# A change to a kernel

A Trainium2 kernel in Tile for eight cores. Each change is traced through the code before it is run; then its result is given, and at the end why.

## The inputs

From the reference program:

~~~python
D_MODEL = 1024
BATCH = 1
SEQ = 512
DEPTH = 1
HEAD_DIM = 64
RWKV_WIDTH = D_MODEL // 2
MOBA_WIDTH = D_MODEL - RWKV_WIDTH
RWKV_HEADS = RWKV_WIDTH // HEAD_DIM
MOBA_HEADS = MOBA_WIDTH // HEAD_DIM
DECAY_RANK = 32
AAA_RANK = 32
GATE_RANK = 96
GN_EPS = 64e-5
L2_EPS = 1e-12
MOBA_BLOCK = 256
MOBA_TOPK = 3
Q_CHUNK = 128
N_GROUPS = 4
EXPERTS_PER_GROUP = 8
D_EXPERT = 256
EXPERT_TOPK = 2
LN_EPS = 1e-5
DEEPNORM_ALPHA = float((2 * DEPTH) ** 0.25)
DEEPNORM_BETA = float((8 * DEPTH) ** -0.25)
NEG_INF = -1e30
RWKV_SPLITS = (RWKV_WIDTH, RWKV_WIDTH, RWKV_WIDTH, DECAY_RANK, AAA_RANK, GATE_RANK)
MOBA_SPLITS = (MOBA_WIDTH, MOBA_WIDTH, MOBA_WIDTH)
RWKV_COLS = sum(RWKV_SPLITS)
IN_COLS = RWKV_COLS + sum(MOBA_SPLITS)
kernel_name = "rwkv7_moba_hier_moe_deepnorm"
_drawn_inputs = setup_float32
def setup_float32(seed: int = 0) -> dict:
    key = jax.random.key(0)
    ks = jax.random.split(key, 32)
    f32 = jnp.float32
    D = D_MODEL
    nrm = lambda k, shape, s: jax.random.normal(k, shape, f32) * s
    return {
        "x": nrm(ks[0], (BATCH, SEQ, D), 1.0),
        "w_in": nrm(ks[1], (D, IN_COLS), D ** -0.5),
        "mu_shift": jax.random.uniform(ks[2], (RWKV_COLS,), f32),
        "w0": nrm(ks[3], (RWKV_WIDTH,), 0.5),
        "w_lora_up": nrm(ks[4], (DECAY_RANK, RWKV_WIDTH), 0.1 * DECAY_RANK ** -0.5),
        "a0": nrm(ks[5], (RWKV_WIDTH,), 0.1),
        "a_lora_up": nrm(ks[6], (AAA_RANK, RWKV_WIDTH), 0.1 * AAA_RANK ** -0.5),
        "g_lora_up": nrm(ks[7], (GATE_RANK, RWKV_WIDTH), GATE_RANK ** -0.5),
        "k_k": 0.85 + nrm(ks[8], (RWKV_WIDTH,), 0.05),
        "k_a": 1.0 + nrm(ks[9], (RWKV_WIDTH,), 0.05),
        "r_k": nrm(ks[10], (RWKV_HEADS, HEAD_DIM), 0.1),
        "gn_w": 1.0 + nrm(ks[11], (RWKV_WIDTH,), 0.01),
        "gn_b": nrm(ks[12], (RWKV_WIDTH,), 0.01),
        "w_out": nrm(ks[13], (D, D), DEEPNORM_BETA * D ** -0.5),
        "ln1_g": 1.0 + nrm(ks[14], (D,), 0.01),
        "ln1_b": nrm(ks[15], (D,), 0.01),
        "w_group": nrm(ks[16], (D, N_GROUPS), D ** -0.5),
        "b_group": nrm(ks[17], (N_GROUPS,), 0.01),
        "w_expert": nrm(ks[18], (D, N_GROUPS * EXPERTS_PER_GROUP), D ** -0.5),
        "b_expert": nrm(ks[19], (N_GROUPS * EXPERTS_PER_GROUP,), 0.01),
        "w1_exp": nrm(ks[20], (N_GROUPS, EXPERTS_PER_GROUP, D, D_EXPERT), D ** -0.5),
        "w3_exp": nrm(ks[21], (N_GROUPS, EXPERTS_PER_GROUP, D, D_EXPERT), D ** -0.5),
        "w2_exp": nrm(ks[22], (N_GROUPS, EXPERTS_PER_GROUP, D_EXPERT, D), DEEPNORM_BETA * D_EXPERT ** -0.5),
        "ln2_g": 1.0 + nrm(ks[23], (D,), 0.01),
        "ln2_b": nrm(ks[24], (D,), 0.01),
    }
def setup_float32(seed=0):
    import zlib
    import numpy as np
    out = dict(_drawn_inputs(seed))
    spreads = {}
    factors = {'w_lora_up': 8.0,
     'a0': 3.434,
     'a_lora_up': 4.569,
     'k_k': 8.0,
     'k_a': 3.345,
     'gn_w': 8.0,
     'gn_b': 8.0,
     'ln1_g': 3.723,
     'ln1_b': 3.895,
     'b_group': 8.0,
     'b_expert': 6.824,
     'ln2_g': 5.815,
     'ln2_b': 5.697}
    for name, (base, spread) in spreads.items():
        noise = np.random.default_rng([zlib.crc32(name.encode()), seed]).standard_normal(out[name].shape)
        drawn = base * np.exp(spread * noise) if base else spread * noise
        out[name] = __import__('jax').numpy.asarray(drawn.astype(out[name].dtype))
    for name, factor in factors.items():
        out[name] = (out[name] * factor).astype(out[name].dtype)
    return out
def setup_inputs():
    return {k: jnp.asarray(v).astype(jnp.bfloat16) for k, v in setup_float32(0).items()}
~~~

## The kernel

This version passes the check below.

~~~python
import contextlib
import math
import ml_dtypes
import numpy as np
import concourse.bass as bass
import concourse.tile as tile
from concourse import mybir
F32 = mybir.dt.float32
BF = mybir.dt.bfloat16
ACT = mybir.ActivationFunctionType
ALU = mybir.AluOpType
AX = mybir.AxisListType
GROUPS = [list(range(8))]
ALPHA = float(2 ** 0.25)
CDEC = 0.5 * math.exp(-0.5)
CAP = 64
def input_shard_spec():
    ax = ("core_a", "core_b", "hbm")
    return {
        "w0": (ax,), "a0": (ax,), "k_k": (ax,), "k_a": (ax,),
        "gn_w": (ax,), "gn_b": (ax,), "r_k": (ax, None),
        "w_lora_up": (None, ax), "a_lora_up": (None, ax), "g_lora_up": (None, ax),
        "w1_exp": (("core_a", "core_b"), "hbm", None, None),
        "w3_exp": (("core_a", "core_b"), "hbm", None, None),
        "w2_exp": (("core_a", "core_b"), "hbm", None, None),
    }
def _consts():
    p = np.arange(128)
    q64 = p % 64
    c64 = np.arange(64)
    e = {}
    e["id"] = np.eye(128)
    e["id2"] = q64[:, None] == c64[None]
    e["ones"] = np.ones((128, 64))
    f = {}
    f["j1"] = 0.5 * (q64[:, None] == q64[None])
    f["pa"] = ALPHA * np.eye(128)
    b = {}
    b["mle"] = q64[:, None] <= c64[None]
    b["mlt"] = q64[:, None] < c64[None]
    b["mL"] = q64[:, None] > c64[None]
    rs = np.ones((128, 4, 64))
    rs[:, :, 0] = 0
    b["rst"] = rs.reshape(128, 256)
    b["cm"] = np.where(p[None] > p[:, None], -1e30, 0.0)
    b["su"] = p[:, None] < p[None]
    b["on"] = np.ones((128, 128))
    d = np.zeros((128, 2, 32))
    for h in range(2):
        d[:, h, h * 16:(h + 1) * 16] = (p % 16)[:, None] == np.arange(16)[None]
    b["dl"] = d.reshape(128, 64)
    al, ad = ALPHA, np.zeros((128, 3, 128))
    for m in range(3):
        w = float(np.float32(al).astype(ml_dtypes.bfloat16))
        ad[:, m] = w * np.eye(128)
        al -= w
    b["ad"] = ad.reshape(128, 384)
    t = np.arange(512)
    hi, lo = (t // 16) * 16, t % 16
    ka = np.zeros((8, 4, 512))
    for h in range(8):
        sl = 2.0 ** (-(h + 1))
        ka[h] = np.stack([sl * hi, sl * lo, sl * np.ones(512), sl * np.ones(512)])
    qa = np.stack([np.ones(512), np.ones(512), -hi, -lo])
    def pack(d, dt):
        off, arrs, o = {}, [], 0
        for k, v in d.items():
            v = np.asarray(v, np.float32)
            off[k] = (o, v.shape[1])
            o += v.shape[1]
            arrs.append(v)
        return np.concatenate(arrs, 1).astype(dt), off
    fa, fo = pack(f, np.float32)
    ea, eo = pack(e, np.float32)
    ba, bo = pack(b, ml_dtypes.bfloat16)
    return fa, fo, ea, eo, ba, bo, ka.astype(ml_dtypes.bfloat16), qa.astype(ml_dtypes.bfloat16)
def kernel(tc: tile.TileContext, ins: dict, outs: list) -> None:
    nc = tc.nc
    x = ins["x"][0]
    w_in = ins["w_in"]
    out = outs[0][0]
    fa, fo, ea, eo, ba, bo, ka, qa = _consts()
    idd = nc.inline_tensor(np.eye(128).astype(ml_dtypes.bfloat16), name="id_tab")
    io = np.broadcast_to(np.arange(1, CAP + 1)[None, :, None], (128, CAP, 16)).reshape(128, CAP * 16)
    iod = nc.inline_tensor(io.astype(ml_dtypes.bfloat16), name="io_tab")
    ced = nc.inline_tensor(ea, name="ce_tab")
    cfd = nc.inline_tensor(fa, name="cf_tab")
    cbd = nc.inline_tensor(ba, name="cb_tab")
    kad = nc.inline_tensor(ka, name="ka_tab")
    qad = nc.inline_tensor(qa, name="qa_tab")
    mm = nc.tensor.matmul
    V, S, G = nc.vector, nc.scalar, nc.gpsimd
    with tc.sbuf_pool(name="sp", bufs=1) as sp, contextlib.ExitStack() as es:
        ph1 = tc.sbuf_pool(name="sb1", bufs=1)
        sb = ph1.__enter__()
        pools = [tc.psum_pool(name="psa", bufs=3), tc.psum_pool(name="psb", bufs=2), tc.psum_pool(name="pse", bufs=2), tc.psum_pool(name="psc", bufs=1)]
        pa_, pb_, pe_, pc_ = [p.__enter__() for p in pools]
        def mkps(pool, nm):
            return lambda shape=(128, 512), dt=F32: pool.tile(list(shape), dt, name=nm, tag=nm)
        ps, psf, psq, pst = mkps(pa_, "ps"), mkps(pb_, "pf"), mkps(pe_, "pq"), mkps(pc_, "pt")
        pid = nc.sync.partition_id()
        XS = sb.tile([128, 4, 1024], BF, name="XS")
        xT = sb.tile([128, 8, 576], BF, name="xT")
        xoT = sb.tile([128, 8, 65], BF, name="xoT")
        IDB = sp.tile([128, 128], BF, name="IDB")
        CB = sp.tile([128, ba.shape[1]], BF, name="CB")
        IO = sp.tile([128, CAP * 16], BF, name="IO")
        CE = sp.tile([128, ea.shape[1]], F32, name="CE")
        CF = sp.tile([128, fa.shape[1]], F32, name="CF")
        W = sb.tile([128, 8, 544], BF, name="W")
        cb = lambda k: CB[:, bo[k][0]:bo[k][0] + bo[k][1]]
        cf = lambda k: CF[:, fo[k][0]:fo[k][0] + fo[k][1]]
        ce = lambda k: CE[:, eo[k][0]:eo[k][0] + eo[k][1]]
        idb = IDB[:]
        wv = w_in.rearrange("(k p) c -> p k c", p=128)
        xv = x.rearrange("(i p) c -> p i c", p=128)
        mu = ins["mu_shift"]
        PV = sb.tile([32, 128], BF, name="PV")
        J_WA, J_R, J_K, J_V, J_W0, J_A0, J_KK, J_KA, _ = range(9)
        V.memset(PV[:], 0.0)
        wu = sb.tile([128, 512], BF, name="wu")
        V.memset(wu[:], 0.0)
        wa = sb.tile([1, 8], F32, name="wa")
        V.memset(wa[:], 0.0)
        WLb = sb.tile([64, 64], BF, name="WLb")
        PV2 = sb.tile([32, 128], BF, name="PV2")
        V.memset(PV2[:], 0.0)
        for i in range(4):
            nc.sync.dma_start(out=XS[:, i, :], in_=xv[:, i, :])
        nc.sync.dma_start(out=W[:, :, 0:64], in_=wv[:, :, 1536:1600])
        S.dma_start(out=IDB[:], in_=idd[:, :])
        S.dma_start(out=PV[6:7, 0:64], in_=ins["k_k"][:].unsqueeze(0))
        S.dma_start(out=PV[7:8, 0:64], in_=ins["k_a"][:].unsqueeze(0))
        S.activation(wa[:], wa[:], ACT.Exp)
        WL = sb.tile([128, 64], F32, name="WL")
        WG = sb.tile([96, 64], F32, name="WG")
        Ka = sb.tile([68, 512], BF, name="Ka")
        Qa = sb.tile([68, 512], BF, name="Qa")
        GNW = sb.tile([128, 64], F32, name="GNW")
        GNB = sb.tile([128, 64], F32, name="GNB")
        XO = sp.tile([128, 512], BF, name="XO")
        WO = sp.tile([128, 8, 1024], BF, name="WO")
        LNB = sp.tile([128, 4, 512], BF, name="LNB")
        LG = sp.tile([16, 128], BF, name="LG")
        GBT = sp.tile([128, 16], F32, name="GBT")
        WR = sp.tile([128, 8, 36], F32, name="WR")
        BR = sp.tile([1, 36], F32, name="BR")
        W1 = [sp.tile([128, 8, 256], BF, name=f"W1_{e}") for e in range(4)]
        W3 = [sp.tile([128, 8, 256], BF, name=f"W3_{e}") for e in range(4)]
        W2 = [sp.tile([128, 2, 1024], BF, name=f"W2_{e}") for e in range(4)]
        def small_loads():
            G.dma_start(out=PV[0:1, 0:64], in_=mu[1536:1600].unsqueeze(0))
            for r, nme in ((4, "w0"), (5, "a0")):
                G.dma_start(out=PV[r:r + 1, 0:64], in_=ins[nme][:].unsqueeze(0))
            G.dma_start(out=WLb[0:32, :], in_=ins["w_lora_up"][:, :])
            G.dma_start(out=WLb[32:64, :], in_=ins["a_lora_up"][:, :])
            G.dma_start(out=PV2[0:1, 0:64], in_=ins["r_k"][:, :])
            G.dma_start(out=PV2[1:2, 0:96], in_=mu[1600:1696].unsqueeze(0))
            G.dma_start(out=WG[:], in_=ins["g_lora_up"][:, :])
            G.dma_start(out=GNW[:], in_=ins["gn_w"][:].partition_broadcast(128))
            G.dma_start(out=GNB[:], in_=ins["gn_b"][:].partition_broadcast(128))
        def router_loads():
            G.dma_start(out=WR[:, :, 0:4], in_=ins["w_group"].rearrange("(k p) c -> p k c", p=128))
            G.dma_start(out=WR[:, :, 4:36], in_=ins["w_expert"].rearrange("(k p) c -> p k c", p=128))
            G.dma_start(out=BR[:, 0:4], in_=ins["b_group"][:].unsqueeze(0))
            G.dma_start(out=BR[:, 4:36], in_=ins["b_expert"][:].unsqueeze(0))
        nc.sync.dma_start(out=PV[1:4, 0:64], in_=mu[0:1536].rearrange("(a b) -> a b", a=3)[:, bass.ds(pid * 64, 64)])
        nc.sync.dma_start(out=W[:, :, 160:224], in_=wv[:, :, bass.ds(pid * 64 + 512, 64)])
        nc.sync.dma_start(out=W[:, :, 224:288], in_=wv[:, :, bass.ds(pid * 64, 64)])
        nc.sync.dma_start(out=W[:, :, 288:352], in_=wv[:, :, bass.ds(pid * 64 + 1024, 64)])
        nc.sync.dma_start(out=CE[:], in_=ced[:, :])
        nc.sync.dma_start(out=CB[:], in_=cbd[:, :])
        for h in range(2):
            nc.sync.dma_start(out=XO[h * 64:(h + 1) * 64, :], in_=x[bass.ds(pid * 64, 64), h * 512:(h + 1) * 512])
        for j in range(3):
            if j == 2:
                nc.sync.dma_start(out=W[:, :, 64:160], in_=wv[:, :, 1600:1696])
            nc.sync.dma_start(out=W[:, :, 352 + j * 64:416 + j * 64], in_=wv[:, :, bass.ds(pid * 64 + 1696 + 512 * j, 64)])
        for j, nme in enumerate(("ln1_g", "ln1_b")):
            nc.sync.dma_start(out=LG[j * 8:(j + 1) * 8, :], in_=ins[nme].rearrange("(k p) -> k p", p=128))
        nc.sync.dma_start(out=Qa[64:68, :], in_=qad[:, :])
        nc.sync.dma_start(out=Ka[64:68, :], in_=kad[bass.ds(pid, 1), :, :].rearrange("o r c -> (o r) c"))
        def mid_loads():
            nc.sync.dma_start(out=CF[:], in_=cfd[:, :])
            nc.sync.dma_start(out=IO[:], in_=iod[:, :])
            wov = ins["w_out"].rearrange("(b r p) n -> b p r n", b=2, p=64)
            for b in range(2):
                nc.sync.dma_start(out=WO[b * 64:(b + 1) * 64, :, :], in_=wov[b])
            for j, nme in enumerate(("ln1_g", "ln1_b", "ln2_g", "ln2_b")):
                for h in range(2):
                    nc.sync.dma_start(out=LNB[h * 64:(h + 1) * 64, j, :], in_=ins[nme][h * 512:(h + 1) * 512].partition_broadcast(64))
            for e in range(4):
                nc.sync.dma_start(out=W1[e][:], in_=ins["w1_exp"][0, e].rearrange("(k p) f -> p k f", p=128))
                nc.sync.dma_start(out=W3[e][:], in_=ins["w3_exp"][0, e].rearrange("(k p) f -> p k f", p=128))
        def late_loads():
            for e in range(4):
                nc.sync.dma_start(out=W2[e][:], in_=ins["w2_exp"][0, e].rearrange("(k p) d -> p k d", p=128))
        Yr = sp.tile([128, 8, 2, 64], BF, name="Yr")
        HG = [sp.tile([128, 8, 256], BF, name=f"HG{j}") for j in range(2)]
        GR = sp.tile([128, 4, 4], F32, name="GR")
        PR = [sp.tile([128, 4, 2, 256], BF, name=f"PR{j}") for j in range(2)]
        OG = [sp.tile([128, 8, 256], BF, name=f"OG{j}") for j in range(2)]
        GDR = sp.tile([96, 8, 64], F32, name="GDR")
        Yrf = Yr[:].rearrange("p s b c -> p s (b c)")
        PRf = [t[:].rearrange("p i h c -> p (i h c)") for t in PR]
        cc = es.enter_context(tc.collective(
            replica_groups=GROUPS, sems=9,
            shared_outs=[Yrf, HG[0][:], HG[1][:], GR[:], PRf[0], PRf[1], OG[0][:], OG[1][:], GDR[:]]))
        def send(k, dst, src, **kw):
            inc = cc.remote_dma_broadcast_einops(dst, src, remote_sem=cc.sems[k], **kw)
            cc.wait_inc(cc.sems[k], inc, acquire=[dst])
        Yh = sp.tile([128, 8, 2, 64], BF, name="Yh")
        halves = [slice(0, 64), slice(64, 128)]
        HP = [(i, a) for i in range(4) for a in range(2)]
        ENG = mybir.EngineType
        ms1 = tc.manual_schedule(engines={ENG.PE, ENG.Activation, ENG.DVE, ENG.Pool})
        ms1.__enter__()
        DP = sb.tile([128, 4, 65], F32, name="DP")
        mh = sp.tile([128, 4], F32, name="mh")
        V.memset(xT[:, :, 0:1], 0.0)
        V.memset(DP[:, :, 0:1], 1.0)
        V.memset(mh[:], -0.5)
        zb = sp.tile([128, 512], BF, name="zb")
        G.memset(zb[:], 0.0)
        G.memset(Yh[64:128, :, 1, :], 0.0)
        pw = ps()
        for _ in range(9):
            mm(pw[:], wu[:, 0:128], wu[:], start=True, stop=True)
        small_loads()
        for i in range(4):
            tp = ps((128, 5, 128), BF)
            tq = (psq, psf)[i % 2]((128, 3, 128), BF)
            for k in range(8):
                nc.tensor.transpose(tp[:, k, :] if k < 5 else tq[:, k - 5, :], XS[:, i, k * 128:(k + 1) * 128], idb)
            V.tensor_copy(xT[:, 0:5, 1 + i * 128:129 + i * 128], tp[:])
            S.copy(xT[:, 5:8, 1 + i * 128:129 + i * 128], tq[:])
        nc.sync.dma_start(out=xoT[:], in_=xT[:, :, bass.ds(pid * 64, 65)])
        mid_loads()
        def par_proj(c0):
            t = ps((128, 4, 65))
            for k in range(8):
                for a in range(2):
                    rhs = xT[:, k, a * 64:a * 64 + 512].rearrange("p (i c) -> p i c", c=128)[:, :, 0:65]
                    mm(t[a * 64:(a + 1) * 64, :, :], W[:, k, c0:c0 + 64], rhs, start=(k == 0), stop=(k == 7))
            return t
        def mix_a(p, j, name):
            t = sb.tile([128, 4, 64], F32, name=name)
            S.activation(t[:], p[:, :, 1:65], ACT.Identity, scale=col(OM, j))
            return t
        def mix_b(t, p, j):
            V.scalar_tensor_tensor(t[:], p[:, :, 0:64], col(PT, j), t[:], op0=ALU.mult, op1=ALU.add)
        col = lambda t, j, n=128: t[0:n, j:j + 1]
        PT = sb.tile([128, 32], F32, name="PT")
        OM = sb.tile([128, 32], F32, name="OM")
        PH = sb.tile([128, 32], F32, name="PH")
        OH = sb.tile([128, 32], F32, name="OH")
        V.tensor_copy(PV[0:8, 64:128], PV[0:8, 0:64])
        pt = psf((128, 32), BF)
        nc.tensor.transpose(pt[:], PV[:], idb[0:32, 0:32])
        V.tensor_copy(PT[:], pt[:])
        V.tensor_scalar(OM[:], PT[:], -1.0, 1.0, op0=ALU.mult, op1=ALU.add)
        V.tensor_scalar(PH[:], PT[:], 0.5, None, op0=ALU.mult)
        V.tensor_scalar(OH[:], PT[:], -0.5, 1.0, op0=ALU.mult, op1=ALU.add)
        for a in range(2):
            V.tensor_copy(WL[halves[a], :], WLb[:])
        pA = par_proj(0)
        pk = par_proj(160)
        LA = mix_a(pA, J_WA, "LA")
        mix_b(LA, pA, J_WA)
        LT = sb.tile([128, 4, 64], F32, name="LT")
        S.activation(LT[:], LA[:], ACT.Tanh)
        pr = par_proj(224)
        kx = mix_a(pk, J_K, "kx")
        mix_b(kx, pk, J_K)
        za = [psf((128, 4, 64)), psf((128, 4, 64))]
        for q in range(2):
            for a in range(2):
                qs = slice(a * 64 + q * 32, a * 64 + q * 32 + 32)
                mm(za[q][halves[a], :, :], WL[qs, :], (LT, LA)[q][qs, :, :], start=True, stop=True,
                   tile_position=(a * 64 + q * 32, a * 64))
        pv = par_proj(288)
        tz = sb.tile([128, 256], F32, name="tz")
        ta = sb.tile([128, 4, 64], F32, name="ta")
        S.activation(tz[:], za[0][:], ACT.Tanh, bias=col(PH, J_W0), scale=0.5)
        V.tensor_scalar(tz[:], tz[:], 1.0, None, op0=ALU.add)
        sq = sb.tile([128, 4, 64], F32, name="sq")
        S.activation(sq[:], kx[:], ACT.Square, scale=col(PT, J_KK))
        S.activation(ta[:], za[1][:], ACT.Tanh, bias=col(PH, J_A0), scale=0.5)
        Lc = sb.tile([128, 256], F32, name="Lc")
        V.tensor_tensor_scan(Lc[:], cb("rst"), tz[:], 0.0, op0=ALU.mult, op1=ALU.add)
        na = sb.tile([128, 4, 64], F32, name="na")
        kt = sb.tile([128, 4, 64], F32, name="kt")
        bb = sb.tile([128, 4, 64], F32, name="bb")
        KP = sb.tile([128, 4, 64], F32, name="KP")
        G.tensor_scalar(na[:], ta[:], -0.5, -0.5, op0=ALU.mult, op1=ALU.add)
        G.tensor_tensor(bb[:], kx[:], na[:], op=ALU.mult)
        G.tensor_scalar(kt[:], ta[:], col(PH, J_KA), col(OH, J_KA), op0=ALU.mult, op1=ALU.add)
        G.tensor_tensor(KP[:], kx[:], kt[:], op=ALU.mult)
        GA = sb.tile([128, 4, 64], F32, name="GA")
        GB = sb.tile([128, 4, 64], F32, name="GB")
        rk = sb.tile([128, 4, 64], F32, name="rk")
        bs = sb.tile([128, 4], F32, name="bs")
        PT2 = sb.tile([128, 2], F32, name="PT2")
        OM2 = sb.tile([128, 1], F32, name="OM2")
        Vm = sb.tile([128, 4, 64], BF, name="Vm")
        VV = sb.tile([128, 4, 64], F32, name="VV")
        t_ = {}
        def qk_mm(h):
            if h == 0:
                t_["c"] = psq()
            for k in (2 * h, 2 * h + 1):
                mm(t_["c"][:], W[:, k, 352:480], xT[:, k, 1:513], start=(k == 0), stop=(k == 7))
        def qk_ev():
            S.activation(Qa[0:64, :], t_["c"][0:64, :], ACT.Copy, scale=0.125)
            S.copy(Ka[0:64, :], t_["c"][64:128, :])
        def vm_mm(h):
            if h == 0:
                t_["vm"] = psq((128, 4, 64))
            for i in (h,):
                for k in range(8):
                    mm(t_["vm"][:, i, :], xT[:, k, 1 + i * 128:129 + i * 128], W[:, k, 480:544], start=(k == 0), stop=(k == 7))
        def vm_ev():
            S.copy(Vm[:], t_["vm"][:])
        GDo = sp.tile([96, 64], F32, name="GDo")
        def gd_mm():
            p = psf((96, 65))
            for k in range(8):
                mm(p[:], W[:, k, 64:160], xoT[:, k, :], start=(k == 0), stop=(k == 7))
            S.activation(GDo[:], p[:, 1:65], ACT.Identity, scale=OM2[0:96, :])
            V.scalar_tensor_tensor(GDo[:], p[:, 0:64], PT2[0:96, 1:2], GDo[:], op0=ALU.mult, op1=ALU.add)
            S.activation(GDo[:], GDo[:], ACT.Tanh, scale=0.5)
            G.tensor_scalar(GDo[:], GDo[:], 0.5, 0.5, op0=ALU.mult, op1=ALU.add)
            send(8, GDR[:], GDo[:], repeat="R p c -> S p R c")
        def par2():
            V.tensor_copy(PV2[0:1, 64:128], PV2[0:1, 0:64])
            p = psf((128, 32), BF)
            nc.tensor.transpose(p[:], PV2[:], idb[0:32, 0:32])
            V.tensor_copy(PT2[:], p[:, 0:2])
            V.tensor_scalar(OM2[:], PT2[:, 1:2], -1.0, 1.0, op0=ALU.mult, op1=ALU.add)
        def par3():
            p = psf((128, 16), BF)
            nc.tensor.transpose(p[:], LG[:], idb[0:16, 0:16])
            V.tensor_copy(GBT[:], p[:])
        def score(i):
            n = (i + 1) * 128
            sc = t_["sc", i] = psq()
            mm(sc[:, 0:n], Qa[:, i * 128:(i + 1) * 128], Ka[:, 0:n], start=True, stop=False)
            mm(sc[:, i * 128:n], idb, cb("cm"), start=False, stop=True)
        def rmax(i):
            n = (i + 1) * 128
            mx = t_["mx", i] = sb.tile([128, 1], F32, name=f"mx{i}")
            V.reduce_max(mx[:], t_["sc", i][:, 0:n], axis=AX.X)
            V.tensor_scalar(mx[:], mx[:], -1.0, None, op0=ALU.mult)
        def expo(i):
            n = (i + 1) * 128
            Pp = t_["P", i] = sb.tile([128, 512], BF, name=f"Pp{i}")
            sm = t_["sm", i] = sb.tile([128, 1], F32, name=f"sm{i}")
            S.activation(Pp[:, 0:n], t_["sc", i][:, 0:n], ACT.Exp, bias=t_["mx", i][:], accum_out=sm[:])
        def rscale(i):
            n = (i + 1) * 128
            Pp, sm = t_["P", i], t_["sm", i]
            V.reciprocal(sm[:], sm[:])
            G.tensor_scalar(Pp[:, 0:n], Pp[:, 0:n], sm[:], 0.0, op0=ALU.mult, op1=ALU.add)
        def flip(i):
            tp = t_["tp", i] = psq((128, 4, 128), BF)
            for j in range(i + 1):
                nc.tensor.transpose(tp[:, j, :], t_["P", i][:, j * 128:(j + 1) * 128], idb)
        def pcopy(i):
            Pq = t_["Pq", i] = sb.tile([128, 4, 128], BF, name=f"Pq{i}")
            S.copy(Pq[:, 0:i + 1, :], t_["tp", i][:, 0:i + 1, :])
        def pv_mm(i):
            ty = t_["ty", i] = psq((128, 2, 64))
            for j in range(i + 1):
                mm(ty[64:128, :, :], Vm[:, j, :], t_["Pq", i][:, j, :], start=(j == 0), stop=(j == i))
        def put(i):
            ty = t_["ty", i]
            S.copy(Yh[64:128, 2 * i:2 * i + 2, 0, :], ty[64:128])
        def gate_pg():
            t_["g"] = psf((128, 4, 64))
            for i in range(4):
                mm(t_["g"][:, i, :], GDR[:, 2 * i:2 * i + 2, :], WG[:], start=True, stop=True)
        def gate_pb():
            t_["b"] = psf((128, 4))
            for i, a in HP:
                hs = halves[a]
                mm(t_["b"][hs, i:i + 1], rk[hs, i, :], PT2[hs, 0:1], start=True, stop=True)
        def gate_bs():
            S.copy(bs[:], t_["b"][:])
        def gate_ga():
            V.tensor_tensor(GA[:], t_["g"][:], GNW[:].unsqueeze(1).to_broadcast([128, 4, 64]), op=ALU.mult)
        def gate_gb():
            G.tensor_tensor(GB[:], VV[:], bs[:].unsqueeze(2).to_broadcast([128, 4, 64]), op=ALU.mult)
            G.tensor_tensor(GB[:], GB[:], GNB[:].unsqueeze(1).to_broadcast([128, 4, 64]), op=ALU.add)
        def gate_gc():
            V.tensor_tensor(GB[:], GB[:], t_["g"][:], op=ALU.mult)
        rr = mix_a(pr, J_R, "rr")
        n2 = ps((128, 4))
        for i, a in HP:
            hs = halves[a]
            mm(n2[hs, i:i + 1], sq[hs, i, :], ce("ones")[hs, 0:1], start=True, stop=True)
        qk_mm(0)
        qk_mm(1)
        DI = sb.tile([128, 4, 64], F32, name="DI")
        Lv = Lc[:].rearrange("p (i c) -> p i c", c=64)
        S.activation(DP[:, :, 1:65], Lv, ACT.Exp, scale=-CDEC)
        S.activation(DI[:], Lv, ACT.Exp, scale=CDEC)
        rn = sb.tile([128, 4], F32, name="rn")
        V.tensor_scalar(rn[:], n2[:], 1e-24, None, op0=ALU.max)
        V.reciprocal(rn[:], rn[:])
        dg = sb.tile([128, 4, 64], F32, name="dg")
        id24 = ce("id2").unsqueeze(1).to_broadcast([128, 4, 64])
        V.tensor_tensor(dg[:], id24, rn[:].unsqueeze(2).to_broadcast([128, 4, 64]), op=ALU.mult)
        nb = ps((128, 4, 64))
        for a in range(2):
            hs = halves[a]
            mm(nb[hs, :, :], ce("ones")[hs, :], dg[hs, :, :], start=True, stop=True)
        RA = sb.tile([128, 4, 2, 64], F32, name="RA")
        KB = sb.tile([128, 4, 2, 64], F32, name="KB")
        V.scalar_tensor_tensor(RA[:, :, 1, :], kx[:], col(PT, J_KK), DP[:, :, 0:64], op0=ALU.mult, op1=ALU.mult)
        V.scalar_tensor_tensor(bb[:], bb[:], col(PT, J_KK), DI[:], op0=ALU.mult, op1=ALU.mult)
        V.tensor_tensor(KB[:, :, 1, :], bb[:], nb[:], op=ALU.mult)
        qk_mm(2)
        vv = mix_a(pv, J_V, "vv")
        DS = sb.tile([128, 4], F32, name="DS")
        for a in range(2):
            S.copy(DS[halves[1 - a], :], DP[halves[a], :, 64])
        MLT = cb("mlt").unsqueeze(1).to_broadcast([128, 4, 64])
        MLE = cb("mle").unsqueeze(1).to_broadcast([128, 4, 64])
        mLb = cb("mL").unsqueeze(1).to_broadcast([128, 4, 64])
        pNt = ps((128, 4, 64))
        pN = ps((128, 4, 64))
        for i, a in HP:
            mm(pNt[halves[a], i, :], KB[halves[a], i, 1, :], RA[halves[a], i, 1, :], start=True, stop=True)
        for i, a in HP:
            mm(pN[halves[a], i, :], RA[halves[a], i, 1, :], KB[halves[a], i, 1, :], start=True, stop=True)
        mix_b(rr, pr, J_R)
        P = sb.tile([128, 4, 64], BF, name="P0")
        PTt = sb.tile([128, 4, 64], BF, name="PT0")
        NT = sb.tile([128, 4, 64], F32, name="NT")
        TB = sb.tile([128, 4, 64], BF, name="TB0")
        V.tensor_tensor(PTt[:], pNt[:], MLT, op=ALU.mult)
        V.tensor_tensor(P[:], pN[:], mLb, op=ALU.mult)
        V.tensor_tensor(NT[:], pNt[:], MLT, op=ALU.mult)
        G.tensor_tensor(TB[:], NT[:], id24, op=ALU.add)
        G.tensor_tensor(rk[:], rr[:], KP[:], op=ALU.mult)
        router_loads()
        qk_mm(3)
        qk_ev()
        V.tensor_tensor(KB[:, :, 0, :], KP[:], DI[:], op=ALU.mult)
        V.tensor_tensor(RA[:, :, 0, :], rr[:], DP[:, :, 1:65], op=ALU.mult)
        NA = sb.tile([128, 4, 64], F32, name="NA")
        MRB = sb.tile([128, 4, 64], F32, name="MRB")
        MRK = sb.tile([128, 4, 64], F32, name="MRK")
        KT = sb.tile([128, 4, 2, 64], F32, name="KT")
        RH = sb.tile([128, 4, 2, 64], F32, name="RH")
        st_ = {}
        def tr_v():
            st_["v"] = psf((128, 4, 64))
            for i, a in HP:
                mm(st_["v"][halves[a], i, :], vv[halves[a], i, :], ce("id2")[halves[a], :], start=True, stop=True)
        def tr_v2():
            S.copy(VV[:], st_["v"][:])
        def tr(src, j, dst, e):
            def f():
                st_[dst] = psf((128, 4, 64))
                for i, a in HP:
                    mm(st_[dst][halves[a], i, :], src[halves[a], i, j, :], ce("id2")[halves[a], :], start=True, stop=True)
            return f
        def mat(nm, kj, rj):
            def f():
                st_[nm] = psf((128, 4, 64))
                for i, a in HP:
                    mm(st_[nm][halves[a], i, :], KB[halves[a], i, kj, :], RA[halves[a], i, rj, :], start=True, stop=True)
            return f
        def zrhs():
            st_["z"] = psf((128, 4, 64))
            for i, a in HP:
                mm(st_["z"][halves[a], i, :], NA[halves[a], i, :], VV[halves[a], i, :], start=True, stop=True)
        def ev(fn):
            return fn
        pT = pst((128, 4, 64))
        def t_init():
            for a in range(2):
                hs = halves[a]
                mm(pT[hs, :, :], ce("id2")[hs, :], NT[hs, :, :], start=True, stop=False, skip_group_check=True)
                mm(pT[hs, :, :], IDB[hs, hs], IDB[hs, hs].unsqueeze(1).to_broadcast([64, 4, 64]), start=False, stop=False, skip_group_check=True)
        def powers(lv, P, PTt):
            p1t = ps((128, 4, 64)) if lv < 5 else None
            p1 = ps((128, 4, 64))
            if lv < 5:
                for i, a in HP:
                    mm(p1t[halves[a], i, :], P[halves[a], i, :], PTt[halves[a], i, :], start=True, stop=True)
            for i, a in HP:
                mm(p1[halves[a], i, :], PTt[halves[a], i, :], P[halves[a], i, :], start=True, stop=True)
            Pn = sb.tile([128, 4, 64], BF, name=f"P{lv}")
            PTn = sb.tile([128, 4, 64], BF, name=f"PX{lv}") if lv < 5 else None
            if lv < 5:
                V.tensor_copy(PTn[:], p1t[:])
            S.copy(Pn[:], p1[:])
            return Pn, PTn
        def grow(lv, Pl, TB):
            for i, a in HP:
                mm(pT[halves[a], i, :], Pl[halves[a], i, :], TB[halves[a], i, :], start=False, stop=(lv == 5), skip_group_check=True)
            if lv < 5:
                TBn = sb.tile([128, 4, 64], BF, name=f"TB{lv}")
                S.copy(TBn[:], pT[:])
                return TBn
        P1, PT1 = powers(1, P, PTt)
        t_init()
        par2()
        par3()
        gd_mm()
        mix_b(vv, pv, J_V)
        vm_mm(0)
        P2, PT2_ = powers(2, P1, PT1)
        TB = grow(1, P1, TB)
        vm_mm(1)
        mat("na", 0, 1)()
        P3, PT3 = powers(3, P2, PT2_)
        TB = grow(2, P2, TB)
        V.tensor_tensor(NA[:], st_["na"][:], MLT, op=ALU.mult)
        tr_v()
        tr_v2()
        vm_mm(2)
        vm_mm(3)
        vm_ev()
        P4, PT4 = powers(4, P3, PT3)
        TB = grow(3, P3, TB)
        zrhs()
        tr(RA, 1, "k", 0)()
        S.copy(RH[:, :, 1, :], st_["z"][:])
        score(3)
        P5, _ = powers(5, P4, PT4)
        V.tensor_copy(RH[:, :, 0, :], st_["k"][:])
        TB = grow(4, P4, TB)
        tr(KB, 1, "kb", 0)()
        rmax(3)
        grow(5, P5, TB)
        expo(3)
        rscale(3)
        TT = sb.tile([128, 4, 64], F32, name="TT")
        S.copy(TT[:, 0:2], pT[:, 0:2])
        V.tensor_copy(TT[:, 2:4], pT[:, 2:4])
        V.tensor_copy(KT[:, :, 1, :], st_["kb"][:])
        tr(KB, 0, "kk", 0)()
        score(2)
        S.copy(KT[:, :, 0, :], st_["kk"][:])
        XX = sb.tile([128, 4, 2, 64], F32, name="XX")
        pxs = [ps((128, 2, 2, 64)), ps((128, 2, 2, 64))]
        for i, a in HP:
            mm(pxs[i // 2][halves[a], i % 2, :, :], TT[halves[a], i, :], RH[halves[a], i, :, :], start=True, stop=True)
        S.copy(XX[:, 0:2], pxs[0][:])
        V.tensor_copy(XX[:, 2:4], pxs[1][:])
        GT = sb.tile([128, 4, 64], F32, name="GT")
        QT = sb.tile([128, 4, 64], F32, name="QT")
        HH = sb.tile([128, 4, 64], F32, name="HH")
        def gh(b):
            ph_ = ps((128, 2, 64))
            pg = ps((128, 2, 64))
            for j in range(2):
                i = 2 * b + j
                for a in range(2):
                    mm(pg[halves[a], j, :], XX[halves[a], i, 0, :], KT[halves[a], i, 1, :], start=True, stop=True)
            for j in range(2):
                i = 2 * b + j
                for a in range(2):
                    hs, ho = halves[a], halves[1 - a]
                    mm(ph_[ho, j, :], KT[hs, i, 0, :], VV[hs, i, :], start=True, stop=False)
                    mm(ph_[ho, j, :], KT[hs, i, 1, :], XX[hs, i, 1, :], start=False, stop=True)
            bl = slice(2 * b, 2 * b + 2)
            V.tensor_tensor(GT[:, bl], pg[:], id24[:, bl], op=ALU.add)
            V.tensor_tensor(HH[:, bl], ph_[:], DS[:, bl].unsqueeze(2).to_broadcast([128, 2, 64]), op=ALU.mult)
        mat("rb", 1, 0)()
        gh(0)
        rmax(2)
        expo(2)
        Ss = [None, HH[halves[1], 0, :]] + [None] * 6
        def step(c):
            i, a = c // 2, c % 2
            hs, ho = halves[a], halves[1 - a]
            nx = sb.tile([128, 64], F32, name=f"S{c + 1}")
            pc = ps((128, 64))
            mm(pc[ho, :], GT[hs, i, :], Ss[c], start=True, stop=True)
            V.scalar_tensor_tensor(nx[ho, :], pc[ho, :], DS[ho, i:i + 1], HH[ho, i, :], op0=ALU.mult, op1=ALU.add)
            Ss[c + 1] = nx[ho, :]
        pys = {}
        def py_b(i):
            py = pys[i] = (pst if i == 3 else ps)((128, 64))
            for a in range(2):
                hs = halves[a]
                c = 2 * i + a
                mm(py[hs, :], MRK[hs, i, :], VV[hs, i, :], start=True, stop=False)
                mm(py[hs, :], MRB[hs, i, :], XX[hs, i, 1, :], start=False, stop=(c == 0))
                if c > 0:
                    mm(py[hs, :], QT[hs, i, :], Ss[c], start=False, stop=True)
        mvs, rss, ycs, tys = {}, {}, {}, {}
        mv2 = [sb.tile([128, 2, 2], F32, name=f"mv{k}") for k in range(2)]
        rs2 = [sb.tile([128, 2], F32, name=f"rs{k}") for k in range(2)]
        def gn_s(i):
            st = sb.tile([128, 6], F32, name=f"st{i}")
            V.bn_stats(st[:], pys[i][:])
            V.bn_aggr(mv2[i // 2][:, i % 2, :], st[:])
        def gn_r(k):
            V.tensor_scalar(rs2[k][:], mv2[k][:, :, 1], 64e-5, None, op0=ALU.add)
            G.tensor_tensor(rs2[k][:], rs2[k][:], mh[:, 0:2], op=ALU.pow)
        def gn_a(i):
            yc = ycs[i] = sb.tile([128, 64], F32, name=f"yc{i}")
            rss[i] = rs2[i // 2][:, i % 2:i % 2 + 1]
            V.scalar_tensor_tensor(yc[:], pys[i][:], mv2[i // 2][:, i % 2, 0:1], GA[:, i, :], op0=ALU.subtract, op1=ALU.mult)
        def gn_b(i):
            V.scalar_tensor_tensor(ycs[i][:], ycs[i][:], rss[i], GB[:, i, :], op0=ALU.mult, op1=ALU.add)
        def gn_t(i):
            ty = tys[i] = psf((64, 2, 64))
            nc.tensor.transpose(ty[:].rearrange("p a c -> p (a c)"), ycs[i][:], ce("id"))
        def gn_c(i):
            S.copy(Yh[0:64, 2 * i:2 * i + 2, 0, :], tys[i][:])
            V.tensor_tensor(Yh[0:64, 2 * i:2 * i + 2, 1, :], tys[i][:], Yh[0:64, 2 * i:2 * i + 2, 0, :], op=ALU.subtract)
        pw = pst()
        def hot(n):
            for _ in range(n):
                mm(pw[:], zb[:, 0:128], zb[:], start=True, stop=True)
        step(1)
        gh(1)
        rscale(2)
        step(2)
        V.tensor_tensor(MRB[:], st_["rb"][:], MLE, op=ALU.mult)
        flip(3)
        pcopy(3)
        mat("rk", 0, 0)()
        step(3)
        score(1)
        pq = psf((128, 4, 64))
        for i, a in HP:
            mm(pq[halves[a], i, :], XX[halves[a], i, 0, :], MRB[halves[a], i, :], start=True, stop=True)
        step(4)
        V.tensor_tensor(MRK[:], st_["rk"][:], MLE, op=ALU.mult)
        gate_pb()
        gate_bs()
        gate_gb()
        step(5)
        V.tensor_tensor(QT[:], pq[:], RA[:, :, 0, :], op=ALU.add)
        gate_pg()
        step(6)
        py_b(0)
        rmax(1)
        expo(1)
        rscale(1)
        py_b(1)
        gate_ga()
        gate_gc()
        gn_s(0)
        gn_s(1)
        gn_r(0)
        py_b(2)
        py_b(3)
        gn_a(0)
        gn_a(1)
        flip(2)
        pcopy(2)
        gn_s(2)
        gn_s(3)
        gn_r(1)
        score(0)
        pv_mm(3)
        put(3)
        gn_b(0)
        gn_b(1)
        gn_t(0)
        gn_t(1)
        rmax(0)
        expo(0)
        rscale(0)
        gn_a(2)
        gn_a(3)
        pv_mm(2)
        put(2)
        flip(1)
        pcopy(1)
        gn_c(0)
        gn_c(1)
        pv_mm(1)
        put(1)
        flip(0)
        pcopy(0)
        gn_b(2)
        gn_b(3)
        gn_t(2)
        gn_t(3)
        gn_c(2)
        pv_mm(0)
        put(0)
        gn_c(3)
        Yhf = Yh[:].rearrange("p s b c -> p s (b c)")
        send(0, Yrf, Yhf, rearrange="R p S c -> S p R c")
        for p in reversed(pools):
            p.__exit__(None, None, None)
        ph1.__exit__(None, None, None)
        ps = mkps(es.enter_context(tc.psum_pool(name="psd", bufs=8, reuse_waits="tile")), "pd")
        late_loads()
        sb = es.enter_context(tc.sbuf_pool(name="sb2", bufs=1, reuse_waits="tile"))
        J = range(2)
        cj = lambda j: slice(j * 256, (j + 1) * 256)
        LNBj = lambda n, j: LNB[:, n, cj(j)]
        def warm(n, pw=None):
            if pw is None:
                pw = ps()
            for _ in range(n):
                mm(pw[:], zb[:, 0:128], zb[:], start=True, stop=True)
        po = [ps((128, 256)) for _ in J]
        ad = cb("ad").rearrange("p (m c) -> p m c", m=3)
        for j in J:
            for m in range(3):
                mm(po[j][:], ad[:, m, :], XO[:, cj(j)], start=(m == 0), stop=False, skip_group_check=True)
        GW = sb.tile([128, 8, 36], F32, name="GW")
        BW = sb.tile([128, 8, 36], F32, name="BW")
        G72 = sb.tile([128, 72], F32, name="G72")
        G.tensor_tensor(GW[:], WR[:], GBT[:, 0:8].unsqueeze(2).to_broadcast([128, 8, 36]), op=ALU.mult)
        G.tensor_tensor(BW[:], WR[:], GBT[:, 8:16].unsqueeze(2).to_broadcast([128, 8, 36]), op=ALU.mult)
        V.reduce_sum(G72[:, 0:36], GW[:].rearrange("p k c -> p c k"), axis=AX.X)
        V.reduce_sum(G72[:, 36:72], BW[:].rearrange("p k c -> p c k"), axis=AX.X)
        warm(2)
        for j in J:
            for r in range(8):
                for b in range(2):
                    for h in range(2):
                        mm(po[j][h * 64:(h + 1) * 64, :], Yr[:, r, b, :], WO[:, r, h * 512 + j * 256:h * 512 + (j + 1) * 256],
                           start=False, stop=(r == 7 and b == 1), skip_group_check=True)
        pgw = ps()
        mm(pgw[0:64, 0:72], ce("ones"), G72[:], start=True, stop=False)
        mm(pgw[0:64, 36:72], ce("ones")[0:1, :], BR[:], start=False, stop=True)
        h0 = sb.tile([128, 512], F32, name="h0")
        class LN:
            def __init__(self, nm, src, n):
                self.src, self.n = src, n
                self.st = sb.tile([128, 2, 6], F32, name=nm + "st")
                self.mv = sb.tile([128, 2], F32, name=nm + "mv")
                self.m2 = sb.tile([128, 1], F32, name=nm + "m2")
                self.ms = sb.tile([128, 2], F32, name=nm + "ms")
                self.t = sb.tile([128, 512], F32, name=nm + "t")
            def stats(self, j):
                V.bn_stats(self.st[:, j, :], self.src[j][:])
            def mean(self):
                mv = self.mv
                V.bn_aggr(mv[:], self.st[:])
                V.scalar_tensor_tensor(mv[:, 1:2], mv[:, 0:1], mv[:, 0:1], mv[:, 1:2], op0=ALU.mult, op1=ALU.add)
                self.pj = ps((128, 2))
                mm(self.pj[:], cf("j1"), mv[:], start=True, stop=True)
            def rstd(self):
                V.tensor_copy(self.ms[:], self.pj[:])
                V.tensor_tensor(self.m2[:], self.ms[:, 0:1], self.ms[:, 0:1], op=ALU.mult)
                V.scalar_tensor_tensor(self.m2[:], self.ms[:, 1:2], 1e-5, self.m2[:], op0=ALU.add, op1=ALU.subtract)
                G.tensor_tensor(self.m2[:], self.m2[:], mh[:, 0:1], op=ALU.pow)
            def center(self, j):
                V.scalar_tensor_tensor(self.t[:, cj(j)], self.src[j][:], self.ms[:, 0:1], LNBj(self.n, j), op0=ALU.subtract, op1=ALU.mult)
            def out(self, dst, j):
                V.scalar_tensor_tensor(dst, self.t[:, cj(j)], self.m2[:], LNBj(self.n + 1, j), op0=ALU.mult, op1=ALU.add)
        L1 = LN("l1", po, 0)
        hT = sb.tile([128, 4, 2, 64], F32, name="hT")
        ptr = [ps((128, 2, 2, 64)) for _ in J]
        L1.stats(0)
        S.copy(h0[:, cj(0)], po[0][:])
        L1.stats(1)
        S.copy(h0[:, cj(1)], po[1][:])
        for j in J:
            for q in J:
                nc.tensor.transpose(ptr[j][:, q, :, :].rearrange("p a c -> p (a c)"), h0[:, (j * 2 + q) * 128:(j * 2 + q + 1) * 128], ce("id"))
            S.copy(hT[:, j * 2:j * 2 + 2], ptr[j][:])
        L1.mean()
        L1.rstd()
        NS = sb.tile([64, 72], F32, name="NS")
        S.activation(NS[:, 0:36], pgw[0:64, 0:36], ACT.Copy, scale=-1.0)
        S.copy(NS[:, 36:72], pgw[0:64, 36:72])
        L1.center(0)
        L1.center(1)
        plg = ps((64, 36))
        for q in range(4):
            for h in range(2):
                mm(plg[:], hT[:, q, h, :], GW[:, h * 4 + q, :], start=(q == 0 and h == 0), stop=(q == 3 and h == 1))
        pgx = [ps((128, 2, 4, 64)) for _ in range(4)]
        for k2 in range(4):
            warm(4 if k2 == 3 else 3, pgx[k2][:].rearrange("p a e s -> p (a e s)"))
        hb = [sb.tile([128, 256], BF, name=f"hb{j}") for j in J]
        def hout(j):
            L1.out(hb[j][:], j)
            send(1 + j, HG[j][:], hb[j][:], repeat="R (k q) c -> S (R q) k c", sizes={"q": 16})
        lg = sb.tile([64, 36], F32, name="lg")
        hout(0)
        V.scalar_tensor_tensor(lg[:], NS[:, 0:36], L1.ms[0:64, 0:1], plg[:], op0=ALU.mult, op1=ALU.add)
        hout(1)
        V.scalar_tensor_tensor(lg[:], lg[:], L1.m2[0:64, :], NS[:, 36:72], op0=ALU.mult, op1=ALU.add)
        t8 = lambda nme, n=1: sb.tile([64, n], F32, name=nme)
        gm, ng, gs, oh, ge, eg, m8, sl, th_, gt = t8("gm"), t8("ng"), t8("gs"), t8("oh", 4), t8("ge", 4), t8("eg", 32), t8("m8", 8), t8("sl", 32), t8("thr", 32), t8("gt", 32)
        V.reduce_max(gm[:], lg[:, 0:4], axis=AX.X)
        V.tensor_scalar(oh[:], lg[:, 0:4], gm[:], 1e30, op0=ALU.is_equal, op1=ALU.mult)
        V.scalar_tensor_tensor(eg[:].rearrange("p (g e) -> p g e", g=4), oh[:].unsqueeze(2).to_broadcast([64, 4, 8]), -1e30,
                               lg[:, 4:36].rearrange("p (g e) -> p g e", g=4), op0=ALU.add, op1=ALU.add)
        V.max(m8[:], eg[:])
        G.tensor_scalar(ng[:], gm[:], -1.0, 0.0, op0=ALU.mult, op1=ALU.add)
        S.activation(ge[:], lg[:, 0:4], ACT.Exp, bias=ng[:], accum_out=gs[:])
        hm = t8("hm")
        V.tensor_scalar(hm[:], m8[:, 1:2], m8[:, 0:1], -0.5, op0=ALU.add, op1=ALU.mult)
        S.activation(th_[:], eg[:], ACT.Tanh, bias=hm[:])
        V.reciprocal(gs[:], gs[:])
        V.tensor_scalar(sl[:], eg[:], m8[:, 1:2], gs[:], op0=ALU.is_ge, op1=ALU.mult)
        V.scalar_tensor_tensor(gt[:], th_[:], 1.0, sl[:], op0=ALU.add, op1=ALU.mult)
        send(3, GR[:], gt[:].rearrange("p (s e) -> p s e", s=8), rearrange="R (i q) S e -> S (R q) i e", sizes={"q": 16})
        hf = sb.tile([128, 512], F32, name="hf")
        for j in J:
            L1.out(hf[:, cj(j)], j)
        mk = sb.tile([128, 16], BF, name="mk")
        GRf = GR[:].rearrange("p i e -> p (i e)")
        V.tensor_scalar(mk[:], GRf, 0.0, None, op0=ALU.is_gt)
        pps = ps()
        mm(pps[:, 0:16], cb("su"), mk[:], start=True, stop=False)
        for i in range(3):
            rhs = mk[:, i * 4:i * 4 + 4].unsqueeze(1).to_broadcast([128, 3 - i, 4])
            mm(pps[:, (i + 1) * 4:16].rearrange("p (i e) -> p i e", e=4), cb("on"), rhs, start=False, stop=(i == 2))
        tp1 = sb.tile([128, 16], BF, name="tp1")
        V.scalar_tensor_tensor(tp1[:], pps[:, 0:16], 1.0, mk[:], op0=ALU.add, op1=ALU.mult)
        SE = [sb.tile([128, CAP, 4], BF, name=f"SE{i}") for i in range(4)]
        SG = [sb.tile([128, CAP, 4], BF, name=f"SG{i}") for i in range(4)]
        iov = IO[:].rearrange("p (s m) -> p s m", m=16)
        XG = sb.tile([128, 8, 4, 64], BF, name="XG")
        for i in range(4):
            V.tensor_tensor(SE[i][:], iov[:, :, i * 4:(i + 1) * 4], tp1[:, i * 4:(i + 1) * 4].unsqueeze(1).to_broadcast([128, CAP, 4]), op=ALU.is_equal)
        Gh = sb.tile([128, 16], BF, name="Gh")
        V.tensor_scalar(Gh[:], GRf, 0.25, None, op0=ALU.mult)
        for i in range(4):
            V.tensor_tensor(SG[i][:], SE[i][:], Gh[:, i * 4:(i + 1) * 4].unsqueeze(1).to_broadcast([128, CAP, 4]), op=ALU.mult)
        for i in range(4):
            rhs = SE[i][:].rearrange("p s e -> p e s")
            for k in range(8):
                h, q = k // 4, k % 4
                mm(pgx[k // 2][:, k % 2, :, :], HG[q // 2][:, h * 4 + i, (q % 2) * 128:(q % 2 + 1) * 128], rhs,
                   start=False, stop=(i == 3), skip_group_check=True)
        for k2 in range(4):
            (V.tensor_copy if k2 % 2 == 0 else S.copy)(XG[:, k2 * 2:k2 * 2 + 2, :, :], pgx[k2][:])
        SGT = sb.tile([128, 2, 4, 128], BF, name="SGT")
        psg = ps((128, 2, 4, 128), BF)
        for u in range(2):
            for i in range(4):
                for e2_ in range(2):
                    nc.tensor.transpose(psg[e2_ * 64:(e2_ + 1) * 64, u, i, :], SG[i][:, :, u * 2 + e2_], idb)
        HD = sb.tile([128, 4, 2, 64], BF, name="HD")
        YG = sb.tile([128, 2, 2, 512], BF, name="YG")
        for u in range(2):
            p1 = ps((128, 2, 2, 64))
            p3 = ps((128, 2, 2, 64))
            for (pt1, Wx) in ((p1, W1), (p3, W3)):
                for e2_ in range(2):
                    e = u * 2 + e2_
                    for f in range(2):
                        for k in range(8):
                            mm(pt1[:, e2_, f, :], Wx[e][:, k, f * 128:(f + 1) * 128], XG[:, k, e, :], start=(k == 0), stop=(k == 7))
            if u == 0:
                S.copy(SGT[:], psg[:])
            th = sb.tile([128, 2, 2, 64], F32, name=f"th{u}")
            S.activation(th[:], p1[:], ACT.Tanh, scale=0.5)
            V.scalar_tensor_tensor(th[:], th[:], 1.0, p1[:], op0=ALU.add, op1=ALU.mult)
            V.tensor_tensor(HD[:, u * 2:u * 2 + 2, :, :], th[:], p3[:], op=ALU.mult)
        for j in J:
            for u in range(2):
                p2 = ps()
                for f in range(2):
                    for e2_ in range(2):
                        e = u * 2 + e2_
                        rhs = W2[e][:, f, :].rearrange("p (h j c) -> p j h c", h=2, j=2)[:, j, :, :]
                        mm(p2[e2_ * 64:(e2_ + 1) * 64, :], HD[:, e, f, :], rhs, start=(f == 0), stop=(f == 1))
                (V.tensor_copy if u == 0 else S.copy)(YG[:, u, j, :], p2[:])
        PO = [sb.tile([128, 4, 2, 256], BF, name=f"PO{j}") for j in J]
        for j in J:
            for i in range(4):
                pc = ps()
                for u in range(2):
                    mm(pc[:], SGT[:, u, i, :], YG[:, u, j, :], start=(u == 0), stop=(u == 1))
                (V.tensor_copy if i % 2 == 0 else S.copy)(PO[j][:, i, :, :].rearrange("p h c -> p (h c)"), pc[:])
            send(4 + j, PRf[j], PO[j][:].rearrange("p i h c -> p (i h c)"), rearrange="R (S q) c -> S (R q) c")
        pf = [ps((128, 256)) for _ in J]
        for j in J:
            mm(pf[j][:], cf("pa"), hf[:, cj(j)], start=True, stop=False, skip_group_check=True)
        dl = cb("dl").rearrange("p (h m) -> p h m", h=2)
        L2 = LN("l2", pf, 2)
        for j in J:
            for i in range(4):
                for h in range(2):
                    c0 = h * 64 + (i // 2) * 32
                    mm(pf[j][c0:c0 + 32, :], dl[:, i % 2, :], PR[j][:, i, h, :],
                       start=False, stop=(i == 3), tile_position=(0, c0), skip_group_check=True)
            L2.stats(j)
        L2.mean()
        L2.rstd()
        L2.center(0)
        L2.center(1)
        ob = [sb.tile([128, 256], BF, name=f"ob{j}") for j in J]
        for j in J:
            L2.out(ob[j][:], j)
            send(6 + j, OG[j][:], ob[j][:], repeat="R p c -> S p R c")
        ov_ = out.rearrange("(r p) (h j c) -> h j p r c", r=8, h=2, j=2)
        for j in J:
            for h in range(2):
                (nc.sync, nc.scalar)[h].dma_start(out=ov_[h, j], in_=OG[j][h * 64:(h + 1) * 64, :, :])
        ms1.__exit__(None, None, None)
~~~

## The check

Each version is built for the chip and then run in the instruction-level simulator with its race detector on. The run must end, and the outputs must be finite and agree with the reference within bounds. A version can fail by a data race, a semaphore race, a deadlock, NaN or inf, wrong values, a read of memory that it has not written, or a refusal by the build. The simulator fills memory that was never written with NaN and refuses most reads of bytes that still belong to an earlier tile. Tile gives a tile its slot at its first write; tiles of one tag take their slots in the order in which the code first writes them, while other ready work may be reordered; a deadlock over slots is found when the kernel is built. The race detector takes semaphore waits and drains, with what follows from them, as order. Queue order serves between TensorE's matmuls and transposes, except in the row-tile case below; on another engine it does not order a compute instruction's write after an earlier compute instruction's read, whatever the distance. It also counts as data races, when nothing orders them, two engines on one PSUM bank and 32-partition quadrant, reads included; two matmuls from different row tiles of one tiling mode into one bank and quadrant; and two Pool instructions in which different Q7 cores both read or both write the same 16 partitions, the cores being counted from each operand's start partition. A wait on an engine's compute instruction covers its earlier compute instructions. Most reads of SBUF or PSUM bytes last written under another tensor's name are refused, padding included.

## Change 1, to the kernel above

~~~diff
--- before.py
+++ after.py
@@ -632,63 +632,67 @@
         pq = psf((128, 4, 64))
         for i, a in HP:
             mm(pq[halves[a], i, :], XX[halves[a], i, 0, :], MRB[halves[a], i, :], start=True, stop=True)
+        rmax(1)
+        expo(1)
         step(4)
         V.tensor_tensor(MRK[:], st_["rk"][:], MLE, op=ALU.mult)
+        score(0)
+        hot(1)
+        step(5)
+        V.tensor_tensor(QT[:], pq[:], RA[:, :, 0, :], op=ALU.add)
+        rscale(1)
+        flip(2)
+        pcopy(2)
         gate_pb()
         gate_bs()
         gate_gb()
-        step(5)
-        V.tensor_tensor(QT[:], pq[:], RA[:, :, 0, :], op=ALU.add)
+        step(6)
+        rmax(0)
+        expo(0)
         gate_pg()
-        step(6)
         py_b(0)
-        rmax(1)
-        expo(1)
-        rscale(1)
         py_b(1)
-        gate_ga()
-        gate_gc()
+        rscale(0)
         gn_s(0)
         gn_s(1)
         gn_r(0)
+        gate_ga()
         py_b(2)
         py_b(3)
+        gn_s(2)
+        gate_gc()
         gn_a(0)
         gn_a(1)
-        flip(2)
-        pcopy(2)
-        gn_s(2)
         gn_s(3)
         gn_r(1)
-        score(0)
         pv_mm(3)
         put(3)
+        flip(1)
+        pcopy(1)
+        hot(1)
+        pv_mm(2)
+        put(2)
         gn_b(0)
         gn_b(1)
+        hot(1)
         gn_t(0)
         gn_t(1)
-        rmax(0)
-        expo(0)
-        rscale(0)
         gn_a(2)
         gn_a(3)
-        pv_mm(2)
-        put(2)
-        flip(1)
-        pcopy(1)
+        gn_b(2)
+        gn_b(3)
         gn_c(0)
         gn_c(1)
         pv_mm(1)
         put(1)
         flip(0)
         pcopy(0)
-        gn_b(2)
-        gn_b(3)
+        hot(1)
         gn_t(2)
         gn_t(3)
-        gn_c(2)
         pv_mm(0)
         put(0)
+        gn_c(2)
         gn_c(3)
         Yhf = Yh[:].rearrange("p s b c -> p s (b c)")
         send(0, Yrf, Yhf, rearrange="R p S c -> S p R c")
~~~

### Trace

1. The diff in order.
 - After the `pq` matmuls, `rmax(1)` and `expo(1)` move up to before `step(4)`. They read `sc1`, tag `pq`, 2 slots.
 - After `MRK`: `score(0)`, `hot(1)`, `step(5)`, `QT`, `rscale(1)`, `flip(2)`, `pcopy(2)`. The `gate_pb/bs/gb` calls move behind these.
 - `step(6)`, `rmax(0)`, `expo(0)`, `gate_pg`, `py_b(0)`, `py_b(1)`, `rscale(0)`. `gate_ga` and `gate_gc` move later.
 - `py_b(2)`, `py_b(3)`, then the `gn_*` calls reordered. `flip(1)`/`pcopy(1)` come before `pv_mm(2)`.
 - Three further `hot(1)` calls: before `pv_mm(2)`, before `gn_t(0)`, before `gn_t(2)`. `hot` writes `pw = pst()`, tag `pt`, pool `psc`, `bufs=1`.
 - `gn_c(2)` moves after `put(0)`.

2. Tag `pq`, two slots. First writes run sc3, sc2, tp3, sc1, sc0, tp2, ty3, tp1, ty2, ty1, tp0, ty0. Can each obtain a slot?
 - sc0 takes tp3's slot, and `pcopy(3)` precedes it.
 - tp2 takes sc1's, last read by `expo(1)`, issued before `step(4)`.
 - ty3 takes tp2's, last read by `pcopy(2)`, issued before `step(6)`.
 - tp1 needs `expo(0)`, ty2 needs `put(3)`, ty1 needs `pcopy(1)`, tp0 needs `put(2)`, ty0 needs `put(1)`.
 All are issued earlier, so this tag has no cycle.

3. Tag `pf`, two slots: rb, rk, pq, b, g, ty0, ty1, ty2, ty3.
 - `b` needs `rk` read by `MRK`, which is before.
 - `g` needs `pq` read by `QT`, which is before `gate_pg`.
 - ty0 needs `gate_bs`. ty1 needs `g` free, last read by `gate_gc`, issued before `gn_t(1)`.
 - ty2 and ty3 need `gn_c(0)` and `gn_c(1)`, both before `gn_t(2)`.
 The order is sound.

4. Tag `ps`, three slots. pc4, pc5, pc6, py0, py1, py2 follow one another. py0 and py1 take slots released by the `nx` reads of earlier steps, and py2 takes pc6's. `gn_s(2)` and `gn_a(2)` read py2 later, and no further `ps` tile of this phase follows. Nothing blocks here.

5. Data dependences of the moved calls.
 - `gn_s(2)` reads `pys[2]`, written by `py_b(2)` before it.
 - `gn_r(1)` follows both `gn_s(2)` and `gn_s(3)`.
 - `gn_a(0)` reads `GA`, written by `gate_ga` before. `gn_b(0)` reads `GB` after `gate_gc`, which itself follows `gate_gb` and `gate_pg`.
 - `flip(2)` reads `Pp2` after `rscale(2)`, `flip(1)` after `rscale(1)`, and `flip(0)` after `rscale(0)`.
 - `gn_c(2)` still precedes the send of `Yh`.
 Every producer is in front of its consumer.

6. `hot` operands. `mm(pw[:], zb[:, 0:128], zb[:], start=True, stop=True)`: `zb` is a [128, 512] BF tile filled by `G.memset(zb[:], 0.0)`, and the output is 512 fp32, one 2 KiB bank. The Trainium skill's PSUM page allows exactly one bank per matmul output. The name `pw` was last rebound to `pst()` just above `hot`, and `warm`'s `pw` is a parameter of its own. The instruction is legal.

7. Tag `pt`, one slot. Which tiles share it? `pT = pst(...)`, `pw = pst()`, and in `py_b`: `(pst if i == 3 else ps)((128, 64))`. Before the change `hot` had no caller, so `pw` was never written and took no slot; the order was pT, then py3. Now:
 - pT is last read by `TT` and is free before the first `hot(1)`, so `pw` takes the slot at that matmul.
 - `py_b(3)` makes the next first write of this tag, and needs `pw` released.
 - `pw` is released after all of its accessors. These include the `hot(1)` after `pcopy(1)`, the one before `gn_t(0)`, and the one before `gn_t(2)`.

8. Could those three matmuls run before `py_b(3)`? All are PE instructions under `tc.manual_schedule(engines={ENG.PE, ...})`, which covers this stretch until `ms1.__exit__`. PE keeps the code order: `hot`, ..., `py_b(3)`, ..., `hot`, `hot`, `hot`. The first matmul of `py_b(3)` waits for the slot, and the slot waits for the last `hot`, which sits behind it on the same queue. A second slot would break the cycle, but `psc` has `bufs=1`. Both tiles are distinct, so nothing is reused in place.

9. The closed cycle is py3 first write → release of `pw` → last `hot(1)` → PE order after py3. It does not depend on timing. Slots are settled while the kernel is built, so it precedes any simulated race, stale read or value. No other fault was found in steps 2 to 6. The forecast is a deadlock over the single `pt` slot, reported at build.

Verdict before the run: it deadlocks (chance of passing: 4 in 100).

### Result

The version deadlocked.

~~~text
concourse.bass_interp.DeadlockException: Deadlock detected!
Tile pt_981 (needed by I-982, InstMatmult from kernel.py::592) is waiting for a slot of tag 'pt' (without tag= or offset=, a tile's tag is its name) of pool 'psc' (bufs=1); all of that tag's slots are held by pt_835.
If the tiles on a line above must be live at the same time, raise bufs= for their tag or give some of them another tag.
Core 0, ins I-983, InstMatmult from kernel.py::593 deadlocked waiting for instruction I-982, InstMatmult from kernel.py::592 to start in instruction I-983
Core 0, ins I-984, InstMatmult from kernel.py::595 deadlocked waiting for instruction I-983, InstMatmult from kernel.py::593 to start in instruction I-984
Core 0, ins I-985, InstMatmult from kernel.py::592 deadlocked waiting for instruction I-984, InstMatmult from kernel.py::595 to start in instruction I-985
Core 0, ins I-986, InstMatmult from kernel.py::593 deadlocked waiting for instruction I-984, InstMatmult from kernel.py::595 to start in instruction I-986
Core 0, ins I-986, InstMatmult from kernel.py::593 deadlocked waiting for instruction I-985, InstMatmult from kernel.py::592 to start in instruction I-986
Core 0, ins I-987, InstMatmult from kernel.py::595 deadlocked waiting for instruction I-984, InstMatmult from kernel.py::595 to start in instruction I-987
Core 0, ins I-987, InstMatmult from kernel.py::595 deadlocked waiting for instruction I-986, InstMatmult from kernel.py::593 to start in instruction I-987
Core 0, ins I-997, InstBNStats from kernel.py::601 deadlocked waiting for instruction I-984, InstMatmult from kernel.py::595 to complete in instruction I-997
Core 0, ins I-997, InstBNStats from kernel.py::601 deadlocked waiting for instruction I-987, InstMatmult from kernel.py::595 to complete in instruction I-997
Core 0, ins I-998, InstBNStatsAggregate from kernel.py::602 deadlocked waiting for instruction I-997, InstBNStats from concourse/ker
~~~

## Trying a fix

Steps 7 to 9 found it: `pt_981` is py3, whose first matmul is I-982, and `pt_835` is the `pw` of `hot`. The added fillers need a bank that is released between calls; `ps` offers one, since every earlier holder's reads precede each filler.

~~~diff
--- before.py
+++ after.py
@@ -616,6 +616,6 @@
             S.copy(Yh[0:64, 2 * i:2 * i + 2, 0, :], tys[i][:])
             V.tensor_tensor(Yh[0:64, 2 * i:2 * i + 2, 1, :], tys[i][:], Yh[0:64, 2 * i:2 * i + 2, 0, :], op=ALU.subtract)
-        pw = pst()
         def hot(n):
+            pw = ps()
             for _ in range(n):
                 mm(pw[:], zb[:, 0:128], zb[:], start=True, stop=True)
~~~

Tag `pt` returns to pT, then py3. Tag `ps` runs pc4, filler, pc5, pc6, py0, py1, py2 and three fillers; these last take banks freed by `gn_a(0)`, `gn_a(1)` and `gn_a(2)`, each in front in the code. No bank is added. The first filler has no reader, and its full-array mode differs from the 64-row tiles. A fault hidden in the reordering remains possible. Chance of passing: 88 in 100.

The patched version passed the check.

The pass confirms that taking `hot`'s bank from `ps`, anew at each call, cures the slot cycle for the check; the patched version was not run on a chip. All four `hot(1)` calls and the reordering stay. One reason given for the patch is wrong: not every earlier holder's reads precede each filler, since `gn_a(2)` reads py2 behind the second and third fillers. Those two need no more than the banks of py0 and py1, whose last reads, `gn_a(0)` and `gn_a(1)`, stand in front of them. The patch gives the fillers no bank of their own: the last three now depend on Vector reads of py tiles. Moving `py_b(3)` to `ps` instead looks possible (not run).

## Why change 1 failed

Tile releases a tile only after all its accessors; that rule comes from how Tile generates releases, as the message shows only that the slot is still held. So on a manually ordered engine, a one-slot tag cannot pass to another tile that is first written there between two uses of its holder on that same engine.

On a chip. The build stops while the instructions are being ordered, so no program exists and nothing reaches a chip.

The trace in hindsight. Steps 7 and 8 decided it and hold. The orders of first writes for `pq` and `pf` in steps 2 and 3 agree with the code; the `ps` order of step 4 holds for the failing version, and the patched version adds the fillers to it. The result fits a manual PE order that holds across `py_b(3)`; the printed lines end before the later `hot` matmuls. The values and races of the reordered calls were not reached in the failing version, though the patched version, which keeps the reordering, passed.

To carry over. When a change first calls a helper that writes one long-lived tile, list every other tile of that tag and the slot count. A first write on a manually ordered engine deadlocks when every slot of its tag is held by a tile that still has a use behind that write on the same engine, or a use that waits for the write in some other way. A later use on another engine that does not wait for the write only delays it.
